# A change to a kernel

A Trainium2 kernel in raw Bass. Each change is traced through the code before it is run; then its result is given, and at the end why.

## The inputs

From the reference program:

~~~python
D_MODEL = 1024
BATCH = 1
SEQ = 256
DEPTH = 2
D_MIX = D_MODEL
SSM_WIDTH = D_MIX // 2
SSM_CH = 16
SSM_GROUPS = SSM_WIDTH // SSM_CH
SSM_STATE = 64
GM_WIDTH = D_MIX - SSM_WIDTH
GM_HEADS = 4
GM_HEAD_DIM = GM_WIDTH // GM_HEADS
GM_CHUNK = 128
D_FF = ((8 * D_MODEL // 3 + 127) // 128) * 128
IN_COLS = SSM_WIDTH + 2 * GM_WIDTH
EPS = 1e-6
DT_MIN = 1e-3
DT_MAX = 1e-1
kernel_name = "hybrid_s5_gmlp_macaron"
_drawn_inputs = setup_inputs
def setup_inputs(seed: int = 0) -> dict:
    key = jax.random.key(seed)
    ks = jax.random.split(key, 26)
    f32 = jnp.float32
    nrm = lambda k, shape, scale: scale * jax.random.normal(k, shape, f32)
    gain = lambda k, shape: 1.0 + 0.05 * jax.random.normal(k, shape, f32)
    n_idx = jnp.arange(SSM_STATE, dtype=f32)
    return {
        "x": jax.random.normal(ks[0], (BATCH, SEQ, D_MODEL), f32),
        "norm_ffn1": gain(ks[1], (DEPTH, D_MODEL)),
        "ffn1_w_in": nrm(ks[2], (DEPTH, D_MODEL, 2 * D_FF), D_MODEL ** -0.5),
        "ffn1_w_out": nrm(ks[3], (DEPTH, D_FF, D_MODEL), D_FF ** -0.5),
        "norm_mix": gain(ks[4], (DEPTH, D_MODEL)),
        "mix_w_in": nrm(ks[5], (DEPTH, D_MODEL, IN_COLS), D_MODEL ** -0.5),
        "ssm_a_re": -0.5 + nrm(ks[6], (DEPTH, SSM_GROUPS, SSM_STATE), 0.01),
        "ssm_a_im": math.pi * n_idx + nrm(ks[7], (DEPTH, SSM_GROUPS, SSM_STATE), 0.01),
        "ssm_log_dt": jax.random.uniform(ks[8], (DEPTH, SSM_GROUPS), f32,
                                         math.log(DT_MIN), math.log(DT_MAX)),
        "ssm_b_re": nrm(ks[9], (DEPTH, SSM_GROUPS, SSM_STATE, SSM_CH), (2 * SSM_CH) ** -0.5),
        "ssm_b_im": nrm(ks[10], (DEPTH, SSM_GROUPS, SSM_STATE, SSM_CH), (2 * SSM_CH) ** -0.5),
        "ssm_c_re": nrm(ks[11], (DEPTH, SSM_GROUPS, SSM_CH, SSM_STATE), (2 * SSM_STATE) ** -0.5),
        "ssm_c_im": nrm(ks[12], (DEPTH, SSM_GROUPS, SSM_CH, SSM_STATE), (2 * SSM_STATE) ** -0.5),
        "ssm_d": nrm(ks[13], (DEPTH, SSM_GROUPS, SSM_CH), 1.0),
        "ssm_glu_w": nrm(ks[14], (DEPTH, SSM_GROUPS, SSM_CH, 2 * SSM_CH), SSM_CH ** -0.5),
        "ssm_glu_b": nrm(ks[15], (DEPTH, SSM_GROUPS, 2 * SSM_CH), 0.02),
        "gm_v_gain": gain(ks[16], (DEPTH, GM_WIDTH)),
        "gm_w_s": nrm(ks[17], (DEPTH, GM_HEADS, GM_CHUNK, GM_CHUNK), 0.5 * GM_CHUNK ** -0.5),
        "gm_b_s": 1.0 + nrm(ks[18], (DEPTH, GM_HEADS, GM_CHUNK), 0.1),
        "gain_ssm_out": gain(ks[19], (DEPTH, SSM_WIDTH)),
        "gain_gm_out": gain(ks[20], (DEPTH, GM_WIDTH)),
        "mix_w_out": nrm(ks[21], (DEPTH, D_MIX, D_MODEL), D_MIX ** -0.5),
        "norm_ffn2": gain(ks[22], (DEPTH, D_MODEL)),
        "ffn2_w_in": nrm(ks[23], (DEPTH, D_MODEL, 2 * D_FF), D_MODEL ** -0.5),
        "ffn2_w_out": nrm(ks[24], (DEPTH, D_FF, D_MODEL), D_FF ** -0.5),
        "norm_final": gain(ks[25], (D_MODEL,)),
    }
def setup_inputs(seed=0):
    import zlib
    import numpy as np
    out = dict(_drawn_inputs(seed))
    spreads = {}
    factors = {'ssm_a_re': 200.0,
     'ssm_glu_b': 2.83,
     'gm_v_gain': 5.142,
     'norm_ffn2': 2.919,
     'ssm_a_im': 26.688,
     'ssm_log_dt': 26.976,
     'ssm_b_re': 35.792,
     'ssm_b_im': 36.144,
     'ssm_c_re': 36.472,
     'ssm_c_im': 36.96}
    for name, (base, spread) in spreads.items():
        noise = np.random.default_rng([zlib.crc32(name.encode()), seed]).standard_normal(out[name].shape)
        drawn = base * np.exp(spread * noise) if base else spread * noise
        out[name] = __import__('jax').numpy.asarray(drawn.astype(out[name].dtype))
    for name, factor in factors.items():
        out[name] = (out[name] * factor).astype(out[name].dtype)
    return out
~~~

## The kernel

This version passes the check below. Parts that the changes do not touch are left out, as marked.

~~~python
import itertools
import math
from contextlib import ExitStack
import numpy as np
import concourse.bass as bass
from concourse import mybir
F32 = mybir.dt.float32
F32R = mybir.dt.float32r
I32 = mybir.dt.int32
ALU = mybir.AluOpType
ACT = mybir.ActivationFunctionType
AXX = mybir.AxisListType.X
DEPTH, L, D, P = 2, 256, 1024, 128
FF = 2816
KT = D // P
FT = FF // P
UB = FF // 256
# ... lines 18 to 21 left out
HEADS = 4
EPS = 1e-6
RAW, RING = 3, 4
# ... lines 25 to 27 left out
DN2 = UP2 + 4 * UB
HALVES = DN2 + FT
UPS, DNS = (UP1, UP2), (DN1, DN2)
GAIN_OUT = 3 * KT * DEPTH
GAINS = GAIN_OUT + 2 * 4 * DEPTH
PREP = 6
LOADS, LATE = 9, 3
# ... lines 35 to 56 stand in the diff
GATES_AT = [{last_half(p, b) + 4: b for b in range(UB)} for p in range(2 * DEPTH)]
QUADRANT = (0, 2, 1, 3)
# ... lines 59 to 66 stand in the diff
    return 3 * (4 * l + a)
def norm_no(l, i):
    return 3 * l + i
def banks_of_stages():
    roles, out = (0, 1, 2, 3), {}
    for l in range(DEPTH):
        for stage in ("ffn1", "mix", "ffn2"):
            out[l, stage] = roles
            c0, c1, t0, t1 = roles
# ... lines 76 to 78 left out
ROLES = banks_of_stages()
FIN = (512, 640)
END_BANK = 2 * ROLES[DEPTH - 1, "ffn2"][0]
def build(nc, a, out):
    stack = ExitStack()
    with stack:
        def sb(name, shape, dt=F32):
            return stack.enter_context(nc.sbuf_tensor(name, shape, dt))
        def sem(name):
            return stack.enter_context(nc.semaphore(name))
        with ExitStack() as first_use:
            h_hi = first_use.enter_context(nc.sbuf_tensor("h_hi", [P, FT, L], F32R))
            h_lo = first_use.enter_context(nc.sbuf_tensor("h_lo", [P, FT, L], F32R))
# ... lines 92 to 99 left out
        with ExitStack() as first_use:
            bp = first_use.enter_context(nc.sbuf_tensor("bp", [P, 2, NQ // 2, T, 2, CH], F32))
            b_raw = first_use.enter_context(nc.sbuf_tensor("b_raw", [P, 2, NQ, CH], F32))
        with ExitStack() as second_use:
            h_re = second_use.enter_context(nc.sbuf_tensor("h_re", [P, NQ, NC + 1], F32))
            h_im = second_use.enter_context(nc.sbuf_tensor("h_im", [P, NQ, NC + 1], F32))
# ... lines 106 to 111 stand in the diff
            sinn = first_use.enter_context(nc.sbuf_tensor("sinn", [P, NQ, NC], F32))
            decay = first_use.enter_context(nc.sbuf_tensor("decay", [P, NQ, NC], F32))
            gw = first_use.enter_context(nc.sbuf_tensor("gw", [P, HEADS, 2, P], F32))
            ws_raw = first_use.enter_context(nc.sbuf_tensor("ws_raw", [P, HEADS, P], F32))
# ... lines 116 to 120 left out
        s_hi = sb("s_hi", [P, 2, 2048], F32R)
        with ExitStack() as last_use:
            xg = [last_use.enter_context(nc.sbuf_tensor(f"xg{t}", [P, D], F32)) for t in range(2)]
        s_lo = sb("s_lo", [P, 2, 2048], F32R)
        hs_lo = sb("hs_lo", [P, 6, 512], F32R)
        hs_hi_last = sb("hs_hi_last", [P, 512], F32R)
        sums_b = sb("sums_b", [P, 2, 2048])
        gfin_area = sb("gfin_area", [P, 2048])
        a21 = sb("a21", [P, 2, P])
# ... lines 130 to 133 left out
        with ExitStack() as second_use:
            areas = [second_use.enter_context(nc.sbuf_tensor(f"area{t}", [P, 2048], F32))[:, :] for t in range(2)]
        x_hi = sb("x_hi", [P, KT, L], F32R)
        x_lo = sb("x_lo", [P, KT, L], F32R)
        areas = [sums_b[:, 0, :], sums_b[:, 1, :]] + areas + [gfin_area[:, :]]
        gfin = gfin_area[:, 0:D]
# ... lines 140 to 145 stand in the diff
        ws_t = ws_raw
        ident = sb("ident", [P, P])
# ... lines 148 to 166 left out
        sums_a = sc[:].rearrange("p i q -> p (i q)")[:, 0:512].rearrange("p (i m) -> p i m", m=P)
# ... lines 168 to 174 left out
        bank = [stack.enter_context(nc.psum_tensor(f"bank{i}", [P, 512], F32)) for i in range(8)]
# ... lines 176 to 182 left out
        hi_done, lo_done, half_done = sem("hi_done"), sem("lo_done"), sem("half_done")
# ... lines 184 to 186 left out
        sil_done, hid_done, hT_done = sem("sil_done"), sem("hid_done"), sem("hT_done")
        hhi_done, hlo_done = sem("hhi_done"), sem("hlo_done")
        const_done, gain_t, gain_done = sem("const_done"), sem("gain_t"), sem("gain_done")
        pool_chain = sem("pool_chain")
        small_done, bp_done, prep_mm, prep_ev = sem("small_done"), sem("bp_done"), sem("prep_mm"), sem("prep_ev")
        pick_done = sem("pick_done")
        msb_done, ktw_done, tables_done, gw_full = sem("msb_done"), sem("ktw_done"), sem("tables_done"), sem("gw_full")
        ku_done = sem("ku_done")
        zs_done, u_done, e_done = sem("zs_done"), sem("u_done"), sem("e_done")
# ... lines 196 to 208 left out
        a21_done, sa_done, sahi_done, salo_done = sem("a21_done"), sem("sa_done"), sem("sahi_done"), sem("salo_done")
        sb_done, p1_done, fold_done = sem("sb_done"), sem("p1_done"), sem("fold_done")
        s_full = [sem(f"s_full{i}") for i in range(5)]
        shi_done, slo_done, seven_done = sem("shi_done"), sem("slo_done"), sem("seven_done")
# ... lines 213 to 219 left out
            g = (i * DEPTH + l) * KT + k
            return gains[:, g:g + 1]
# ... lines 222 to 235 stand in the diff
            c0, _, t0, t1_ = ROLES[l, stage_of(2 * j)]
            if b == UB - 1:
                return bank[2 * c0]
            return bank[2 * (t1_ if b in (2, 3, 6, 7) else t0) + b % 2]
        def gate_bank(l, i, f):
            c0, c1, _, _ = ROLES[l, "mix"]
            return bank[2 * (c0, c1)[i // 2] + i % 2][:, f * L:f * L + L]
        def stage_of(i):
            return ("ffn1", "mix", "ffn2")[i]
# ... lines 245 to 248 left out
        def _(sp):
# ... lines 250 to 268 left out
            def load_rows(l, c, w, k):
                s = room(l, c)
                src = w[l, k * P:(k + 2) * P, :].rearrange("(t p) m -> p t m", p=P)
                sp.dma_start(raw[:, s, :].rearrange("p (t m) -> p t m", t=2), src).then_inc(raw_full[s], 32)
            def load_in(l, j, kk):
                s = room(l, IN // 2 + 2 * j + kk)
                col = (0, 1024, 512)[j]
                src = a["mix_w_in"][l, kk * 512:kk * 512 + 512, col:col + 512].rearrange("(t p) m -> p t m", p=P)
                sp.dma_start(raw[:, s, :].rearrange("p (t m) -> p t m", t=4), src).then_inc(raw_full[s], 32)
            def load_seven(l, c, w, k):
                s = room(l, c)
                src = w[l, k * P:(k + 2) * P, :].rearrange("(t p) m -> p t m", p=P)
# ... lines 281 to 301 stand in the diff
                if p == 0:
                    load_up(l, j, w_in, 0, 1)
                    load_up(l, j, w_in, 1, 1)
# ... lines 305 to 312 stand in the diff
                            else:
                                sp.wait_ge(half_done, half(l, 0))
# ... lines 315 to 317 left out
                    if j == 0 and b == 3:
                        load_late(l)
# ... lines 320 to 333 stand in the diff
            def load_gains():
# ... lines 335 to 337 left out
                for i, name in enumerate(("gain_ssm_out", "gain_gm_out")):
                    first = GAIN_OUT + i * 4 * DEPTH
# ... lines 340 to 393 left out
        def _(pe):
# ... lines 395 to 481 left out
            def hidden_turn(l, j, b):
                f = 2 * l + j
                pe.wait_ge(hid_done, 2 * UB * f + 2 * b + 2)
                if b > 3:
                    pe.wait_ge(hlo_done, UB * f + b // 4 * 4)
                for ft in range(2):
                    for h in range(2):
                        c = ft * L + h * P
                        ins = nc.tensor.transpose(hidden_bank(l, j, b)[:, c:c + P],
                                                  hid[:, b % 4, h, ft * P:ft * P + P], ident[:, :])
                ins.then_inc(hT_done, 1)
# ... lines 493 to 499 left out
            def rows_half(s, a_hi, a_lo, pairs, first, last):
                return rows_part(s, a_hi, a_lo, pairs, first, last, ((0, 0), (0, 1), (1, 0), (1, 1)))
            def last_rows(l, h, a_of, pairs, c, t):
                tok, w = slice(t * P, t * P + P), slice(c * 512, c * 512 + 512)
                for q in range(2):
                    s = half(l, h + q) % RING
                    a_hi, a_lo = a_of(q)
# ... lines 507 to 512 left out
            def end_rows(l, h, pairs):
                for c, t, n in ((0, 0, 512), (1, 0, 512), (0, 1, 512), (1, 1, 256)):
                    tok, w = slice(t * P, t * P + P), slice(c * 512, c * 512 + n)
                    for q in range(END_ROWS):
                        if c == t == 0:
                            pe.wait_ge(lo_done, half(l, h + q) + 1)
                        s, k = half(l, h + q) % RING, FT - END_ROWS + q
# ... lines 520 to 526 stand in the diff
                          w_hi[:, s, 768:1024], w_lo[:, s, 768:1024], q == 0, q == END_ROWS - 1).then_inc(half_done, 1)
            def stage_end(l, h, a_of, pairs, nxt, prep=None):
                for q in range(2):
                    pe.wait_ge(lo_done, half(l, h + q) + 1)
# ... lines 531 to 573 left out
            def prep_groups(p, m, o_w, o_x, o_m):
# ... lines 575 to 585 left out
                for i in range(2):
                    for r in range(2):
                        for q in range(4):
                            n = 2 * m + i
                            ins = mm(o_x[32 * q:32 * q + 32, i * T * CH:(i + 1) * T * CH],
                                     cw[:, r, n * 4 + q, 0, :, :].rearrange("p g c -> p (g c)"),
# ... lines 592 to 599 stand in the diff
                        tok = slice(t * P, t * P + P)
                        a_hi.append(h_hi[:, k + kk, tok])
# ... lines 602 to 609 stand in the diff
                    w = slice(b * 512, b * 512 + 512)
# ... lines 611 to 619 stand in the diff
                product(p1[:, :], a11, *plain(B11), first, last)
                product(c12[:, :], 4 + S4, *plain(B22), False, False)
                product(c11[:, :], a12, *plain(B21), False, False).then_inc(half_done, 2)
                pe.wait_ge(slo_done, m + 1)
                product(p5[:, :], 4 + S1, *summed(T1), first, last)
                product(p7[:, :], 4 + S3, *summed(T3), first, last)
                product(p6[:, :], 4 + S2, *summed(T2), first, last)
                product(c21[:, :], a22, *summed(T4), False, False).then_inc(seven_done, 1)
            def ffn(l, j):
                f = 2 * l + j
                c0, c1, t0, t1_ = ROLES[l, stage_of(2 * j)]
# ... lines 631 to 634 left out
                pairs = (t1_, c1)
                if j == 0:
                    pe.wait_ge(prep_ev, l * PREP + 2)
                pe.wait_ge(hid_done, 2 * UB * f + 2 * (UB - 2) + 2)
# ... lines 639 to 663 stand in the diff
                        m_turn(bank[2 * t0]).then_inc(prep_mm, 1)
                pe.wait_ge(hlo_done, UB * f + UB)
                if end:
                    end_rows(l, DNS[j] + FT - END_ROWS, pairs)
# ... lines 668 to 671 left out
            def in_block(l, b, part):
                c0, c1, t0, t1_ = ROLES[l, "mix"]
                for hh in part:
                    wide_half(l, 1, IN + 4 * b + hh, hh, b == 0, (c0, c1, c0)[b])
            def mix(l):
                c0, c1, t0, t1_ = ROLES[l, "mix"]
# ... lines 678 to 810 left out
                ffn(l, 1)
# ... lines 812 to 825 stand in the diff
                if l == DEPTH:
                    return
                n = half(l, h)
# ... lines 829 to 889 left out
            def gate(l, j, b):
                f = 2 * l + j
                pair = ROLES[l, stage_of(2 * j)][b % 2]
                act.wait_ge(half_done, half(l, UPS[j] + last_half(f, b)) + 1)
                if b == 0:
                    act.wait_ge(rstd_done, norm_no(l, 2 * j) + 1)
                if b > 1:
                    act.wait_ge(hid_done, 2 * UB * f + 2 * (b - 2) + 2)
                for t in range(2):
                    A(sil[:, b % 2, t, :], bank[2 * pair + t][:, 0:256], ACT.Silu,
# ... lines 900 to 921 stand in the diff
            def prep_c(p, o):
                act.wait_ge(prep_mm, p * PREP + 2)
                A(cd[:, 0, 0].rearrange("p q c -> p (q c)"), o[:, 0:256], ACT.Copy)
                A(cd[:, 0, 1].rearrange("p q c -> p (q c)"), o[:, 256:512], ACT.Copy, scale=-1.0).then_inc(prep_ev, 1)
            def prep_ws(p, o):
                act.wait_ge(prep_mm, p * PREP + 3)
# ... lines 928 to 941 left out
            def prep_groups(p, m, o_w, o_x, o_m):
                act.wait_ge(prep_mm, p * PREP + 4 + m)
                act.wait_ge(pick_done, 2)
                for i in range(2):
                    q = 8 * m + 4 * i
                    for b in range(2):
                        A(eb[:, q + b:q + 4:2], o_w[i].rearrange("p (k a m) -> p a k m", k=2, a=2), ACT.Copy,
                          scale=pick[:, b:b + 1])
# ... lines 950 to 954 left out
            def ffn(l, j):
                f = 2 * l + j
                c0, c1, t0, t1_ = ROLES[l, stage_of(2 * j)]
# ... lines 958 to 961 left out
                for h in range(4 if f else 5, 4 * UB + FT + 2):
# ... lines 963 to 979 stand in the diff
                            act.wait_ge(gain_t, 2)
                            A(gains[:, KT * DEPTH:GAINS], bank[2 * t1_ + 1][:, KT * DEPTH:GAINS],
                              ACT.Copy).then_inc(gain_done, 1)
# ... lines 983 to 1107 left out
        def _(dve):
            TT, TS, STT = nc.vector.tensor_tensor, nc.vector.tensor_scalar, nc.vector.scalar_tensor_tensor
            def split(l, h):
# ... lines 1111 to 1116 left out
                if seven_of(h) is not None:
                    if h % 2 == 0:
                        dve.wait_ge(hi_done, n + 2)
                        TT(w_lo[:, n % RING:n % RING + 2, :].rearrange("p s m -> p (s m)")[:, 0:1536], raw[:, s, 0:1536],
                           w_hi[:, n % RING:n % RING + 2, :].rearrange("p s m -> p (s m)")[:, 0:1536].bitcast(F32),
                           ALU.subtract).then_inc(lo_done, 2)
                    return
# ... lines 1124 to 1149 stand in the diff
                else:
                    dve.wait_ge(acc_done, sums(l, acc) + 2 * c + t + 1)
                xb = x[:, t, c * 512:c * 512 + 512]
                STT(xb, bank[2 * pair + t][:, :], scale, xb, ALU.mult, ALU.add).then_inc(x_done, 1)
            def x_rest(l, i, k):
                pair = ROLES[l, stage_of(i)][2 + k // 4]
                dve.wait_ge(xhi_done, 8 * norm_no(l, i) + k // 2 * 2 + 2)
                STT(x_lo[:, k, :], turned(pair, k % 4), gain_of(l, i, k), x_hi[:, k, :].bitcast(F32),
                    ALU.mult, ALU.subtract).then_inc(xlo_done, 1)
            def mean(n, t0=0, t1=2):
                STT(ms_c[:, t0:t1], ssq[:, t0:t1], EPS, ssq[:, 2 + t0:2 + t1], ALU.add, ALU.add).then_inc(ms_done, 1)
# ... lines 1161 to 1168 stand in the diff
                x_rest(l, i, 0)
                residual(before, acc, pairs[1], last_half, 1, 0, scales[0])
                residual(before, acc, pairs[1], last_half, 1, 1, scales[1])
# ... lines 1172 to 1205 left out
            def hidden(l, j, b):
# ... lines 1207 to 1210 left out
                if b > 3:
                    dve.wait_ge(hT_done, UB * f + b - 3)
                for t in range(2):
                    dve.wait_ge(sil_done, 2 * UB * f + 2 * b + t + 1)
# ... lines 1215 to 1248 stand in the diff
                TT(xb[0][0], xb[0][0], p1, ALU.add).then_inc(fold_done, 1)
                dve.wait_ge(fold_done, n + 4)
                STT(u3, p7[:, :], -0.5, u2, ALU.mult, ALU.add).then_inc(fold_done, 1)
                TT(xb[0][1], xb[0][1], u2, ALU.add).then_inc(fold_done, 1)
                dve.wait_ge(fold_done, n + 5)
                TT(xb[1][0], xb[1][0], u3, ALU.add).then_inc(fold_done, 1)
                TT(xb[1][1], xb[1][1], u3, ALU.add).then_inc(fold_done, 1)
            def ffn(l, j):
# ... lines 1257 to 1259 left out
                elif j == 0:
                    norm_in(l, 0, UPS[j], ACC_FFN2, (0.5, 0.5), DN2 + FT - 1)
                else:
                    norm_in(l, 2, UPS[j], ACC_SSM, (ors[:, 2:3], ors[:, 3:4]), OUT + KT - 1)
                for h in range(4 if f else 5, 4 * UB + FT + 1):
# ... lines 1265 to 1283 stand in the diff
                norm_in(l, 1, IN, ACC_FFN1, (0.5, 0.5), DN1 + FT - 1)
                for h in range(4, 7):
# ... lines 1286 to 1291 left out
                flat = "p q n -> p (q n)"
# ... lines 1293 to 1379 left out
            def end_gain(t, n, c0, c1):
                dve.wait_ge(x_done, residuals(DEPTH - 1, ACC_FFN2) + n)
# ... lines 1382 to 1388 stand in the diff
            end_residual(1, 0)
# ... lines 1390 to 1412 left out
        def _(pool):
# ... lines 1414 to 1480 left out
            def prep_rest(p):
# ... lines 1482 to 1553 left out
                def make_tables(n, last):
# ... lines 1555 to 1569 left out
                    if n == NC:
# ... lines 1571 to 1576 stand in the diff
                tt(dg, ident[96:128, 96:128].unsqueeze(1).broadcast_to([32, NQ, 32]),
# ... lines 1578 to 1580 left out
            def mix(l):
                c = slice(1, NC + 1)
                norm(norm_no(l, 1))
# ... lines 1584 to 1589 stand in the diff
                    nc.gpsimd.tensor_tensor(t1[:, q, :], t1[:, q, :], t3[:, q, :], ALU.add).then_inc(turn_done, 1)
                    pool.wait_ge(rot_done, l * 8 + 4 * hf + 4)
                    nc.gpsimd.tensor_tensor(t2[:, q, :], t2[:, q, :], h_re[:, q, c], ALU.subtract).then_inc(turn_done, 1)
                def state(hf):
                    q = slice(8 * hf, 8 * hf + 8)
                    pool.wait_ge(un_done, l * 8 + 4 * hf + 2)
                    nc.gpsimd.tensor_tensor(h_re[:, q, c], h_re[:, q, c], t2[:, q, :], ALU.subtract).then_inc(re_done, 1)
# ... lines 1597 to 1658 left out
~~~

## The check

Each version is built for the chip and then run in the instruction-level simulator with its race detector on. The run must end, and the outputs must be finite and agree with the reference within bounds. A version can fail by a data race, a semaphore race, a deadlock, NaN or inf, wrong values, a read of memory that it has not written, or a refusal by the build. The simulator fills memory that was never written with NaN and refuses most reads of bytes that still belong to an earlier tile. The race detector takes semaphore waits and drains, with what follows from them, as order. Queue order serves between TensorE's matmuls and transposes, except in the row-tile case below; on another engine it does not order a compute instruction's write after an earlier compute instruction's read, whatever the distance. It also counts as data races, when nothing orders them, two engines on one PSUM bank and 32-partition quadrant, reads included; two matmuls from different row tiles of one tiling mode into one bank and quadrant; and two Pool instructions in which different Q7 cores both read or both write the same 16 partitions, the cores being counted from each operand's start partition. A wait on an engine's compute instruction covers its earlier compute instructions. Most reads of SBUF or PSUM bytes last written under another tensor's name are refused, padding included.

## Change 1, to the kernel above

~~~diff
--- before.py
+++ after.py
@@ -35,22 +35,24 @@
 PREP_SMALL, PREP_C = 2, 6
 TURNS_AT = {4: (0, 1, 2, 3), 8: (4, 5, 6, 7)}
 HIDDEN_AT = (21, 22, 23, 24, 37, 38, 39, 40, 4 * UB + 5, 4 * UB + 6, 4 * UB + 7)
-GROUPS_AT = (11, 16)
+GROUPS_AT = (14, 17)
 SLOT_GM, SLOT_SSM = (4, 5, 6, 7), (0, 1, 4, 5)
 ACC_FFN1, ACC_GM, ACC_SSM, ACC_FFN2 = range(4)
 END_ROWS = 3
 FIRST = ((0, 0), (0, 1), (1, 0), (1, 1), (0, 2), (0, 3), (1, 2), (1, 3))
 def last_half(p, b):
     return 5 if p == b == 0 else 4 * b + 3
-SEVEN = (2, 3, 4, 5, 6, 7, 8)
-N7 = len(SEVEN)
-AREA = (0, 1, 0, 1, 4, 2, 3)
-LOAD_AT = (26, 28, 36, 38, 40, 4 * UB + 8, 4 * UB + 10)
-SUMS_AT = ((25, 25), (29, 29), (36, 36), (41, 41), (4 * UB + 3, 4 * UB + 3), (4 * UB + 5, 4 * UB + 6),
-           (4 * UB + 9, 4 * UB + 11))
-SPLIT_AT = (28, 31, 4 * UB + 9, 4 * UB + 11, 4 * UB + 13, 4 * UB + 15, 4 * UB + 17)
+ORDER = ((0, 1, 2, 3, 8, 9, 4, 5, 6, 7, 10), tuple(range(UB)))
+SEVEN = ((4, 5), (2, 3, 4, 5, 6, 7, 8))
+N7 = (len(SEVEN[0]), len(SEVEN[1]))
+AREA = ((2, 3), (0, 1, 0, 1, 4, 2, 3))
+LOAD_AT = ((4 * UB + 8, 4 * UB + 10), (26, 28, 36, 38, 40, 4 * UB + 8, 4 * UB + 10))
+SUMS_AT = (((4 * UB + 5, 4 * UB + 5), (4 * UB + 8, 4 * UB + 8)),
+           ((25, 25), (29, 29), (36, 36), (41, 41), (4 * UB + 3, 4 * UB + 3), (4 * UB + 5, 4 * UB + 6),
+            (4 * UB + 9, 4 * UB + 11)))
+SPLIT_AT = ((4 * UB + 7, 4 * UB + 11), (28, 31, 4 * UB + 9, 4 * UB + 11, 4 * UB + 13, 4 * UB + 15, 4 * UB + 17))
 TAIL_AT, TAIL = 4 * UB + 5, (8, 9, 10)
-FOLD_AT = 4 * UB + 2 * SEVEN[-1] + 5
+FOLD_AT = tuple(4 * UB + 2 * slots[-1] + 5 for slots in SEVEN)
 S3, S1, S2, S4 = range(4)
 T3, T1, T2, T4 = range(4)
 B11, B22, B21 = range(3)
@@ -59,8 +61,15 @@
 def half(l, h):
     return l * HALVES + h
 def seven_of(h):
-    slot = (h - DN2) // 2
-    return SEVEN.index(slot) if h >= DN2 and slot in SEVEN else None
+    for j in range(2):
+        if DNS[j] <= h < DNS[j] + FT and (h - DNS[j]) // 2 in SEVEN[j]:
+            return SEVEN[j].index((h - DNS[j]) // 2)
+    return None
+def seven_no(l, j, i):
+    return l * (N7[0] + N7[1]) + j * N7[0] + i
+def seven_tile(j, b):
+    slot = ORDER[j].index(b)
+    return SEVEN[j].index(slot) if slot in SEVEN[j] else None
 def residuals(l, a):
     return 4 * (4 * l + a)
 def sums(l, a):
@@ -106,6 +115,9 @@
         hs_hi = sb("hs_hi", [P, 5, 512], F32R)
         with ExitStack() as first_use:
             cw = first_use.enter_context(nc.sbuf_tensor("cw", [P, 2, NQ, T + 1, 2, CH], F32))
+            with ExitStack() as early:
+                e_hi = early.enter_context(nc.sbuf_tensor("e_hi", [P, 2048], F32R))
+                e_lo = early.enter_context(nc.sbuf_tensor("e_lo", [P, 2048], F32R))
             eb = first_use.enter_context(nc.sbuf_tensor("eb", [P, NQ, 2, P], F32))
             kt_w = first_use.enter_context(nc.sbuf_tensor("kt_w", [P, NQ, T, 32], F32))
             cosn = first_use.enter_context(nc.sbuf_tensor("cosn", [P, NQ, NC], F32))
@@ -140,6 +152,8 @@
         with ExitStack() as first_use:
             sil = first_use.enter_context(nc.sbuf_tensor("sil", [P, 2, 2, 256], F32))
         hs_end = sb("hs_end", [P, 2, 512], F32R)
+        with ExitStack() as second_use:
+            hs_first = second_use.enter_context(nc.sbuf_tensor("hs_first", [P, 4, 512], F32R))
         hid = sb("hid", [P, 4, 2, 256])
         junk = [sil[:, t].rearrange("p h m -> p (h m)") for t in range(2)]
         ws_p = cosn[:].rearrange("p q n -> p (q n)")[:, 0:HEADS * P].rearrange("p (i s) -> p i s", i=HEADS)
@@ -222,14 +236,32 @@
         def gain_out_of(l, kind, i):
             g = GAIN_OUT + (kind * DEPTH + l) * 4 + i
             return gains[:, g:g + 1]
-        def hs_hi_of(i):
+        def hs_hi_of(j, i):
+            if j == 0:
+                return hs_first[:, 2 * i, :]
             return hs_hi[:, i, :] if i < 5 else hs_hi_last[:, :] if i == 5 else hs_end[:, 0, :]
-        def hs_lo_of(i):
+        def hs_lo_of(j, i):
+            if j == 0:
+                return hs_first[:, 2 * i + 1, :]
             return hs_lo[:, i, :] if i < 6 else hs_end[:, 1, :]
-        def sums_full(m):
-            i = m % N7
-            uses = [q for q in range(N7) if AREA[q] == AREA[i]]
-            return s_full[AREA[i]], ((m // N7) * len(uses) + uses.index(i) + 1) * 32
+        def s_of(j, i):
+            if j:
+                return s_hi[:, i % 2, :], s_lo[:, i % 2, :]
+            if i == 0:
+                return e_hi[:, :], e_lo[:, :]
+            return x_hi[:].rearrange("p k c -> p (k c)"), x_lo[:].rearrange("p k c -> p (k c)")
+        def sums_scratch(j):
+            if j:
+                return sums_a, a21[:, :, :]
+            flat = sil[:].rearrange("p a t m -> p (a t m)")
+            return (flat[:, 0:4 * P].rearrange("p (i m) -> p i m", i=4),
+                    flat[:, 4 * P:6 * P].rearrange("p (i m) -> p i m", i=2))
+        def fold_area(j):
+            return areas[0] if j else areas[2]
+        def sums_full(l, j, i):
+            t = AREA[j][i]
+            before = l * (AREA[0] + AREA[1]).count(t) + (AREA[0].count(t) if j else 0)
+            return s_full[t], (before + AREA[j][:i + 1].count(t)) * 32
         def turned(pair, k):
             return bank[2 * pair + k // 2][:, (k % 2) * L:(k % 2) * L + L]
         def hidden_bank(l, j, b):
@@ -281,21 +313,21 @@
                 dst = raw[:, s, 0:1536].rearrange("p (q m) -> p q m", q=3)
                 sp.dma_start(dst[:, 0:3:2, :], src[:, :, 0:512]).then_inc(raw_full[s], 16)
                 sp.dma_start(dst[:, 1, :], src[:, 1, 512:1024]).then_inc(raw_full[s], 16)
-            def load_sums(l, h):
-                for i in range(N7):
-                    if LOAD_AT[i] == h:
-                        m = l * N7 + i
-                        if i == 0:
+            def load_sums(l, j, w, h):
+                for i in range(N7[j]):
+                    if LOAD_AT[j][i] == h:
+                        m = seven_no(l, j, i)
+                        if AREA[j][i] in (2, 3):
+                            sp.wait_ge(half_done, half(l, DNS[j]))
+                        elif i == 0:
                             sp.wait_ge(half_done, half(l, UP2) + 1)
-                        if i in (2, 3):
+                        elif i in (2, 3):
                             sp.wait_ge(slo_done, m - 1)
-                        if i > 4:
-                            sp.wait_ge(half_done, half(l, DN2))
-                        k = 2 * SEVEN[i]
-                        src = a["ffn2_w_out"][l, k * P:(k + 2) * P, :].rearrange("(t p) m -> p t m", p=P)
-                        dst = areas[AREA[i]].rearrange("p (t c m) -> p t c m", t=2, c=2)
+                        k = 2 * ORDER[j][SEVEN[j][i]]
+                        src = w[l, k * P:(k + 2) * P, :].rearrange("(t p) m -> p t m", p=P)
+                        dst = areas[AREA[j][i]].rearrange("p (t c m) -> p t c m", t=2, c=2)
                         for c in range(2):
-                            sp.dma_start(dst[:, :, 1 - c, :], src[:, :, c * 512:c * 512 + 512]).then_inc(s_full[AREA[i]], 16)
+                            sp.dma_start(dst[:, :, 1 - c, :], src[:, :, c * 512:c * 512 + 512]).then_inc(s_full[AREA[j][i]], 16)
             def load_ffn(l, j):
                 w_in, w_out = (a["ffn1_w_in"], a["ffn2_w_in"])[j], (a["ffn1_w_out"], a["ffn2_w_out"])[j]
                 p = 2 * l + j
@@ -305,8 +337,7 @@
                 for b in range(2 if p == 0 else 0, UB):
                     for kk in range(2):
                         load_up(l, j, w_in, b, kk)
-                        if j:
-                            load_sums(l, 4 * b + 2 * kk)
+                        load_sums(l, j, w_out, 4 * b + 2 * kk)
                         if j == 0 and b == 2 and kk == 0:
                             if l == 0:
                                 load_gains()
@@ -320,14 +351,13 @@
                     if j == 0 and 5 <= b < 9:
                         load_gate(l, b - 5)
                 for k in range(0, FT, 2):
-                    if j:
-                        load_sums(l, 4 * UB + k)
-                    if j and k // 2 in SEVEN:
-                        load_seven(l, (DNS[j] + k) // 2, w_out, k)
+                    load_sums(l, j, w_out, 4 * UB + k)
+                    if k // 2 in SEVEN[j]:
+                        load_seven(l, (DNS[j] + k) // 2, w_out, 2 * ORDER[j][k // 2])
                     else:
-                        load_rows(l, (DNS[j] + k) // 2, w_out, k)
+                        load_rows(l, (DNS[j] + k) // 2, w_out, 2 * ORDER[j][k // 2])
                 if p == 2 * DEPTH - 1:
-                    sp.wait_ge(slo_done, l * N7 + AREA.index(4) + 1)
+                    sp.wait_ge(slo_done, seven_no(l, j, AREA[j].index(4)) + 1)
                     sp.dma_start(gfin, a["norm_final"].unsqueeze(0).broadcast_to([P, D])).then_inc(gfin_full, 16)
             def small(dst, src, full=small_full):
                 sp.dma_start(dst, src).then_inc(full, 16)
@@ -520,7 +550,7 @@
                         ins = three(bank[2 * pairs[c] + t][:, 0:n], h_hi[:, k, tok], h_lo[:, k, tok],
                                     w_hi[:, s, w], w_lo[:, s, w], False, q == END_ROWS - 1)
                     ins.then_inc(acc_done, 1)
-                pe.wait_ge(p1_done, l + 1)
+                pe.wait_ge(p1_done, 2 * l + 2)
                 for q in range(END_ROWS):
                     s, k = half(l, h + q) % RING, FT - END_ROWS + q
                     three(bank[END_BANK][:, 0:256], h_hi[:, k, P:2 * P], h_lo[:, k, P:2 * P],
@@ -592,8 +622,8 @@
                                      bp[:, r, 2 * n + q // 2, :, q % 2, :],
                                      start=r == 0, stop=r == 1, tile_position=(0, 32 * q))
                 ins.then_inc(prep_mm, 1)
-            def seven_rows(l, i, h, k, pairs, extra):
-                s, n = half(l, h) % RING, (l * N7 + i) % 2
+            def seven_rows(l, j, i, h, k, pairs, extra):
+                s, (t_hi, t_lo) = half(l, h) % RING, s_of(j, i)
                 a_hi, a_lo = [], []
                 for kk in range(2):
                     for t in range(2):
@@ -602,8 +632,8 @@
                         a_lo.append(h_lo[:, k + kk, tok])
                 a11, _, a12, a22 = range(4)
                 for q in range(4):
-                    a_hi.append(hs_hi_of(i)[:, q * P:q * P + P])
-                    a_lo.append(hs_lo_of(i)[:, q * P:q * P + P])
+                    a_hi.append(hs_hi_of(j, i)[:, q * P:q * P + P])
+                    a_lo.append(hs_lo_of(j, i)[:, q * P:q * P + P])
                 def product(o, a_, b_hi, b_lo, first, last):
                     return three(o, a_hi[a_], a_lo[a_], b_hi, b_lo, first, last)
                 def plain(b):
@@ -611,9 +641,9 @@
                     return w_hi[:, s:s + 2, :].rearrange("p s m -> p (s m)")[:, w], w_lo[:, s:s + 2, :].rearrange("p s m -> p (s m)")[:, w]
                 def summed(b):
                     w = slice(b * 512, b * 512 + 512)
-                    return s_hi[:, n, w], s_lo[:, n, w]
-                first, last = i == 0, i == N7 - 1
-                m = l * N7 + i
+                    return t_hi[:, w], t_lo[:, w]
+                first, last = i == 0, i == N7[j] - 1
+                m = seven_no(l, j, i)
                 c11, c12, c21 = bank[2 * pairs[0]], bank[2 * pairs[1]], bank[2 * pairs[0] + 1]
                 p1, p5, p6, p7 = extra
                 pe.wait_ge(lo_done, half(l, h) + 2)
@@ -639,25 +669,28 @@
                 end = f == 2 * DEPTH - 1
                 for k in range(FT - (END_ROWS if end else 2)):
                     h = DNS[j] + k
-                    if j and k // 2 in SEVEN:
+                    b = ORDER[j][k // 2]
+                    if k // 2 in SEVEN[j]:
                         if k % 2 == 0:
-                            i = SEVEN.index(k // 2)
+                            i = SEVEN[j].index(k // 2)
+                            if j == 0:
+                                pe.wait_ge(prep_ev, l * PREP + 3)
                             pe.wait_ge(hlo_done, UB * f + UB)
-                            pe.wait_ge(salo_done, l * N7 + i + 1)
-                            seven_rows(l, i, h, k, pairs, (bank[2 * c0], bank[2 * c0 + 1], bank[2 * t0], bank[2 * t0 + 1]))
+                            pe.wait_ge(salo_done, seven_no(l, j, i) + 1)
+                            seven_rows(l, j, i, h, 2 * b, pairs, (bank[2 * c0], bank[2 * c0 + 1], bank[2 * t0], bank[2 * t0 + 1]))
                         continue
-                    pe.wait_ge(hlo_done, UB * f + k // 2 + 1)
+                    pe.wait_ge(hlo_done, UB * f + b + 1)
                     pe.wait_ge(lo_done, half(l, h) + 1)
-                    rows_half(half(l, h) % RING, h_hi[:, k, :], h_lo[:, k, :], pairs, k == 0, False).then_inc(half_done, 1)
+                    rows_half(half(l, h) % RING, h_hi[:, 2 * b + k % 2, :], h_lo[:, 2 * b + k % 2, :], pairs, k == 0, False).then_inc(half_done, 1)
                     if k == 1:
-                        for b in range(8, UB):
-                            hidden_turn(l, j, b)
+                        for tile in range(8, UB):
+                            hidden_turn(l, j, tile)
                         if j == 0:
                             prep_ws(l, bank[2 * c0 + 1])
                     if j == 0 and k in GROUPS_AT:
                         m = GROUPS_AT.index(k)
                         if m == 0:
-                            pe.wait_ge(hlo_done, UB * f + UB)
+                            pe.wait_ge(fold_done, 8 * f + 5)
                         prep_groups(l, m, (bank[2 * c0], bank[2 * c0 + 1]), bank[2 * t0 + 1], bank[2 * t0])
                     if j == 0 and k == FT - 3:
                         pe.wait_ge(prep_ev, l * PREP + PREP - 1)
@@ -812,14 +845,18 @@
         @block.scalar
         def _(act):
             A = nc.scalar.activation
-            def sums_split(l, h):
-                for i in range(N7):
-                    if SPLIT_AT[i] == h:
-                        m = l * N7 + i
+            def sums_split(l, j, h):
+                for i in range(N7[j]):
+                    if SPLIT_AT[j][i] == h:
+                        m = seven_no(l, j, i)
                         act.wait_ge(sb_done, 4 * m + 4)
-                        if m > 1:
+                        if j and i > 1:
                             act.wait_ge(seven_done, m - 1)
-                        A(s_hi[:, m % 2, :], areas[AREA[i]], ACT.Copy).then_inc(shi_done, 1)
+                        if j == 0 and i == 0 and l:
+                            act.wait_ge(e_done, 2 * l)
+                        if j == 0 and i == 1:
+                            act.wait_ge(slo_done, m)
+                        A(s_of(j, i)[0], areas[AREA[j][i]], ACT.Copy).then_inc(shi_done, 1)
             def split(l, h):
                 if h >= HALVES:
                     l, h = l + 1, h - HALVES
@@ -900,22 +937,28 @@
                       scale=rstd_c[:, t:t + 1]).then_inc(sil_done, 1)
             def hidden_hi(l, j, b):
                 act.wait_ge(hT_done, UB * (2 * l + j) + b + 1)
-                if j and b in SEVEN:
-                    m = l * N7 + SEVEN.index(b)
+                if seven_tile(j, b) is not None:
+                    m = seven_no(l, j, seven_tile(j, b))
+                    a_21 = sums_scratch(j)[1]
                     act.wait_ge(sa_done, 3 * m)
-                    A(a21[:, 0, :], hidden_bank(l, j, b)[:, P:2 * P], ACT.Copy)
-                    A(a21[:, 1, :], hidden_bank(l, j, b)[:, P:2 * P], ACT.Copy, scale=-1.0).then_inc(a21_done, 1)
+                    if j == 0:
+                        act.wait_ge(hid_done, 2 * UB * (2 * l + j + 1))
+                    A(a_21[:, 0, :], hidden_bank(l, j, b)[:, P:2 * P], ACT.Copy)
+                    A(a_21[:, 1, :], hidden_bank(l, j, b)[:, P:2 * P], ACT.Copy, scale=-1.0).then_inc(a21_done, 1)
                 A(h_hi[:, 2 * b:2 * b + 2, :].rearrange("p k c -> p (k c)"), hidden_bank(l, j, b)[:, :],
                   ACT.Copy).then_inc(hhi_done, 1)
-            def sums_hi(l, b):
-                m = l * N7 + SEVEN.index(b)
+            def sums_hi(l, j, b):
+                i = seven_tile(j, b)
+                m = seven_no(l, j, i)
                 act.wait_ge(sa_done, 3 * m + 3)
-                if m % N7 == 6:
+                if j == 0:
+                    act.wait_ge(hT_done, UB * (2 * l + j + 1))
+                elif i == 6:
                     act.wait_ge(hid_done, 2 * UB * (2 * l + 2))
-                A(hs_hi_of(m % N7), sums_a.rearrange("p i m -> p (i m)"), ACT.Copy).then_inc(sahi_done, 1)
+                A(hs_hi_of(j, i), sums_scratch(j)[0].rearrange("p i m -> p (i m)"), ACT.Copy).then_inc(sahi_done, 1)
             def first_product(l, j):
-                act.wait_ge(seven_done, l * N7 + N7)
-                A(sums_b[:, 0, 0:512], bank[2 * ROLES[l, "ffn2"][0]][:, :], ACT.Copy, scale=0.5).then_inc(p1_done, 1)
+                act.wait_ge(seven_done, seven_no(l, j, N7[j]))
+                A(fold_area(j)[:, 0:512], bank[2 * ROLES[l, stage_of(2 * j)][0]][:, :], ACT.Copy, scale=0.5).then_inc(p1_done, 1)
             def prep_small(p, o):
                 act.wait_ge(prep_mm, p * PREP + 1)
                 A(sv[:, :], o[:, 0:76], ACT.Copy).then_inc(prep_ev, 1)
@@ -963,17 +1006,17 @@
                     if h in GATES_AT[f]:
                         gate(l, j, GATES_AT[f][h])
                     split(l, UPS[j] + h)
-                    if j:
-                        sums_split(l, h)
-                    if j and h < TAIL_AT and h - 1 in HIDDEN_AT and HIDDEN_AT.index(h - 1) in SEVEN:
-                        sums_hi(l, HIDDEN_AT.index(h - 1))
+                    sums_split(l, j, h)
+                    if not (j and h >= TAIL_AT):
+                        if h - 1 in HIDDEN_AT and seven_tile(j, HIDDEN_AT.index(h - 1)) is not None:
+                            sums_hi(l, j, HIDDEN_AT.index(h - 1))
+                        if h in HIDDEN_AT:
+                            hidden_hi(l, j, HIDDEN_AT.index(h))
                     if j and h == TAIL_AT:
                         for b in TAIL:
                             hidden_hi(l, j, b)
-                        sums_hi(l, TAIL[0])
-                    elif h in HIDDEN_AT and not (j and h > TAIL_AT):
-                        hidden_hi(l, j, HIDDEN_AT.index(h))
-                    if j and h == FOLD_AT:
+                        sums_hi(l, j, TAIL[0])
+                    if h == FOLD_AT[j]:
                         first_product(l, j)
                     if j == 0:
                         if f == 0 and h == 4 * PREP_SMALL + 5:
@@ -1124,26 +1167,26 @@
                 dve.wait_ge(hi_done, n + 1)
                 TT(w_lo[:, n % RING, :], raw[:, s, (n % 2) * 1024:(n % 2) * 1024 + 1024],
                    w_hi[:, n % RING, :].bitcast(F32), ALU.subtract).then_inc(lo_done, 1)
-            def sums_make(l, h):
-                for i in range(N7):
-                    m = l * N7 + i
-                    q = areas[AREA[i]].rearrange("p (i m) -> p i m", i=4)
-                    if SUMS_AT[i][0] == h:
-                        dve.wait_ge(*sums_full(m))
+            def sums_make(l, j, h):
+                for i in range(N7[j]):
+                    m = seven_no(l, j, i)
+                    q = areas[AREA[j][i]].rearrange("p (i m) -> p i m", i=4)
+                    if SUMS_AT[j][i][0] == h:
+                        dve.wait_ge(*sums_full(l, j, i))
                         TT(q[:, T1, :], q[:, 0, :], q[:, T1, :], ALU.subtract).then_inc(sb_done, 1)
                         dve.wait_ge(sb_done, 4 * m + 1)
                         TT(q[:, T3, :], q[:, 0, :], q[:, 2, :], ALU.subtract).then_inc(sb_done, 1)
-                    if SUMS_AT[i][1] == h:
+                    if SUMS_AT[j][i][1] == h:
                         dve.wait_ge(sb_done, 4 * m + 2)
                         TT(q[:, T2, :], q[:, 2, :], q[:, T1, :], ALU.subtract).then_inc(sb_done, 1)
                         dve.wait_ge(sb_done, 4 * m + 3)
                         TT(q[:, T4, :], q[:, 3, :], q[:, T2, :], ALU.subtract).then_inc(sb_done, 1)
-            def sums_split(l, h):
-                for i in range(N7):
-                    if SPLIT_AT[i] == h:
-                        m = l * N7 + i
-                        dve.wait_ge(shi_done, m + 1)
-                        TT(s_lo[:, m % 2, :], areas[AREA[i]], s_hi[:, m % 2, :].bitcast(F32), ALU.subtract).then_inc(slo_done, 1)
+            def sums_split(l, j, h):
+                for i in range(N7[j]):
+                    if SPLIT_AT[j][i] == h:
+                        t_hi, t_lo = s_of(j, i)
+                        dve.wait_ge(shi_done, seven_no(l, j, i) + 1)
+                        TT(t_lo, areas[AREA[j][i]], t_hi.bitcast(F32), ALU.subtract).then_inc(slo_done, 1)
             def residual(l, acc, pair, last_half, c, t, scale):
                 if c and t:
                     dve.wait_ge(half_done, half(l, last_half) + 1)
@@ -1161,8 +1204,10 @@
             def norm_in(l, i, h, acc, scales, last_half):
                 pairs = ROLES[l, stage_of(i)]
                 before = l - 1 if i == 0 else l
+                if acc == ACC_FFN1:
+                    dve.wait_ge(fold_done, 8 * (2 * before + 1))
                 if acc == ACC_FFN2:
-                    dve.wait_ge(fold_done, 8 * before + 8)
+                    dve.wait_ge(fold_done, 8 * (2 * before + 2))
                 residual(before, acc, pairs[0], last_half, 0, 0, scales[0])
                 residual(before, acc, pairs[0], last_half, 0, 1, scales[1])
                 split(l, h + 1)
@@ -1215,34 +1260,35 @@
                     STT(hid[:, b % 4, t, :], bank[2 * pair + t][:, 256:512], rstd_c[:, t:t + 1], sil[:, b % 2, t, :],
                         ALU.mult, ALU.mult).then_inc(hid_done, 1)
             def hidden_lo(l, j, b):
-                if j and b in SEVEN:
-                    m = l * N7 + SEVEN.index(b)
+                if seven_tile(j, b) is not None:
+                    m = seven_no(l, j, seven_tile(j, b))
+                    s_a, a_21 = sums_scratch(j)
                     tiles = hidden_bank(l, j, b)[:, :].rearrange("p (i m) -> p i m", i=4)
                     dve.wait_ge(a21_done, m + 1)
                     if m > 0:
                         dve.wait_ge(salo_done, m)
                     dve.wait_ge(hhi_done, UB * (2 * l + j) + b + 1)
-                    TT(sums_a[:, 0:2, :], tiles[:, 0:4:3, :], a21[:, :, :], ALU.subtract).then_inc(sa_done, 1)
+                    TT(s_a[:, 0:2, :], tiles[:, 0:4:3, :], a_21, ALU.subtract).then_inc(sa_done, 1)
                     dve.wait_ge(sa_done, 3 * m + 1)
-                    TT(sums_a[:, S2, :], sums_a[:, S1, :], tiles[:, 0, :], ALU.subtract).then_inc(sa_done, 1)
+                    TT(s_a[:, S2, :], s_a[:, S1, :], tiles[:, 0, :], ALU.subtract).then_inc(sa_done, 1)
                     dve.wait_ge(sa_done, 3 * m + 2)
-                    TT(sums_a[:, S4, :], tiles[:, 2, :], sums_a[:, S2, :], ALU.subtract).then_inc(sa_done, 1)
+                    TT(s_a[:, S4, :], tiles[:, 2, :], s_a[:, S2, :], ALU.subtract).then_inc(sa_done, 1)
                 dve.wait_ge(hhi_done, UB * (2 * l + j) + b + 1)
                 TT(h_lo[:, 2 * b:2 * b + 2, :].rearrange("p k c -> p (k c)"), hidden_bank(l, j, b)[:, :],
                    h_hi[:, 2 * b:2 * b + 2, :].rearrange("p k c -> p (k c)").bitcast(F32),
                    ALU.subtract).then_inc(hlo_done, 1)
-            def sums_lo(l, b):
-                m = l * N7 + SEVEN.index(b)
-                dve.wait_ge(sahi_done, m + 1)
-                TT(hs_lo_of(m % N7), sums_a.rearrange("p i m -> p (i m)"), hs_hi_of(m % N7).bitcast(F32),
+            def sums_lo(l, j, b):
+                i = seven_tile(j, b)
+                dve.wait_ge(sahi_done, seven_no(l, j, i) + 1)
+                TT(hs_lo_of(j, i), sums_scratch(j)[0].rearrange("p i m -> p (i m)"), hs_hi_of(j, i).bitcast(F32),
                    ALU.subtract).then_inc(salo_done, 1)
             def fold(l, j):
-                c0, c1, t0, t1_ = ROLES[l, "ffn2"]
+                c0, c1, t0, t1_ = ROLES[l, stage_of(2 * j)]
                 p5, p6, p7 = bank[2 * c0 + 1], bank[2 * t0], bank[2 * t0 + 1]
-                p1, u2, u3 = (sums_b[:, 0, i * 512:i * 512 + 512] for i in range(3))
+                p1, u2, u3 = (fold_area(j)[:, i * 512:i * 512 + 512] for i in range(3))
                 xb = [[x[:, t, c * 512:c * 512 + 512] for c in range(2)] for t in range(2)]
-                n = 8 * l
-                dve.wait_ge(p1_done, l + 1)
+                n = 8 * (2 * l + j)
+                dve.wait_ge(p1_done, 2 * l + j + 1)
                 STT(u2, p6[:, :], 0.5, p1, ALU.mult, ALU.add).then_inc(fold_done, 1)
                 STT(xb[0][1], p5[:, :], 0.5, xb[0][1], ALU.mult, ALU.add).then_inc(fold_done, 1)
                 STT(xb[1][1], p5[:, :], 0.5, xb[1][1], ALU.mult, ALU.add).then_inc(fold_done, 1)
@@ -1265,19 +1311,18 @@
                     if h in GATES_AT[f]:
                         hidden(l, j, GATES_AT[f][h])
                     split(l, UPS[j] + h)
-                    if j:
-                        sums_split(l, h)
-                    if j and h < TAIL_AT and h - 1 in HIDDEN_AT and HIDDEN_AT.index(h - 1) in SEVEN:
-                        sums_lo(l, HIDDEN_AT.index(h - 1))
+                    sums_split(l, j, h)
+                    if not (j and h >= TAIL_AT):
+                        if h - 1 in HIDDEN_AT and seven_tile(j, HIDDEN_AT.index(h - 1)) is not None:
+                            sums_lo(l, j, HIDDEN_AT.index(h - 1))
+                        if h in HIDDEN_AT:
+                            hidden_lo(l, j, HIDDEN_AT.index(h))
                     if j and h == TAIL_AT:
                         for b in TAIL:
                             hidden_lo(l, j, b)
-                        sums_lo(l, TAIL[0])
-                    elif h in HIDDEN_AT and not (j and h > TAIL_AT):
-                        hidden_lo(l, j, HIDDEN_AT.index(h))
-                    if j:
-                        sums_make(l, h)
-                    if j and h == FOLD_AT:
+                        sums_lo(l, j, TAIL[0])
+                    sums_make(l, j, h)
+                    if h == FOLD_AT[j]:
                         fold(l, j)
             def mix(l):
                 c0, c1, t0, t1_ = ROLES[l, "mix"]
@@ -1382,7 +1427,7 @@
                 TT(xg[t][:, c0:c1], x[:, t, c0:c1], gfin[:, c0:c1], ALU.mult).then_inc(xg_done, 1)
             dve.wait_ge(gfin_full, 16)
             first_sum = sums(DEPTH - 1, ACC_FFN2)
-            dve.wait_ge(fold_done, 8 * DEPTH)
+            dve.wait_ge(fold_done, 8 * 2 * DEPTH)
             dve.wait_ge(acc_done, first_sum + 1)
             end_residual(0, 0)
             dve.wait_ge(acc_done, first_sum + 2)
@@ -1571,6 +1616,7 @@
                         copy(decay[:, :, :], spread(S(29), NC))
                         nc.gpsimd.memset(decay[:, :, 0:1], 0.0).then_inc(tables_done, 1)
                 make_tables(1, NC)
+            def prep_tail(p):
                 pool.wait_ge(tables_done, p + 1)
                 pool.wait_ge(prep_ev, p * PREP + PREP)
                 dg = pt1[96:128, :].rearrange("p (q c) -> p q c", c=32)
@@ -1584,6 +1630,7 @@
                 pool.wait_ge(half_done, half(l, DN1 + FT - 1) + 1)
                 link(nc.gpsimd.memset(h_re[:, :, 0:1], 0.0))
                 nc.gpsimd.memset(h_im[:, :, 0:1], 0.0).then_inc(ku_done, 1)
+                prep_tail(l)
                 for hf in range(2):
                     q = slice(8 * hf, 8 * hf + 8)
                     pool.wait_ge(rot_done, l * 8 + 4 * hf + 2)
~~~

### Trace

1. Hunks in order.
- Constants: `GROUPS_AT` becomes (14, 17). `ORDER`, `SEVEN`, `AREA`, `LOAD_AT`, `SUMS_AT`, `SPLIT_AT`, `FOLD_AT` are indexed by `j`; ffn1 gets slots 4, 5.
- `seven_of`, `seven_no`, `seven_tile`: 9 groups a layer.
- `e_hi`, `e_lo` are allocated and freed just before `eb`; `hs_first` just before `hid`.
- Helpers `s_of`, `sums_scratch` (`sil`), `fold_area`, `sums_full`.
- SP: `load_sums` for both `j`; rows follow `ORDER`; `slo_done` index.
- PE: `p1_done` 2l+2; `seven_rows` in ffn1 on banks 2c0, 2c0+1, 2t0, 2t0+1; waits on `prep_ev` and `fold_done`.
- ACT and DVE: `sums_split`, `hidden_hi`/`hidden_lo`, `sums_hi`/`sums_lo`, `first_product`, `fold` for both `j`; `fold_done` counts double.
- Pool: the end of `prep_rest` becomes `prep_tail`, called in `mix` after the two memsets.

2. Numbers. UB = 11, 4·UB = 44. For j = 0: slots 4, 5 hold blocks 8, 9; loads at 52, 54; sums at 49, 52; splits at 51, 55; fold at 44+10+5 = 59. `seven_no`: layer 0 gives 0, 1 and 2..8; layer 1 gives 9, 10 and 11..17.

3. `sums_full` counts. Area 2 is used once per `j`: 32 and 64 in layer 0, 96 and 128 in layer 1. Each load gives 2×16. Area 0, layer 1, i = 0: before = 2, target 96, after two loads in layer 0. The targets match the increments.

4. Which bytes are `areas[2]` and `areas[3]`? They are 8 KiB each and are freed just before `x_hi` and `x_lo` (8·256·4 = 8 KiB each), so they lie over them.
- Can the load overwrite operands of the up matmuls? `sp.wait_ge(half_done, half(l, DNS[j]))` holds it until all up halves end.
- i = 0: area 2 splits into `e_hi`, `e_lo`.
- i = 1: ACT writes `x_hi` over area 2 after `slo_done >= m`, the last DVE read of area 2. DVE reads area 3 and writes `x_lo` on the same elements.
- PE reads both under the names that wrote them, after `slo_done >= m + 1`.
- `first_product` writes area 2 after `seven_done >= 2`, which covers PE's reads of `x_hi`.
- `norm_in` waits `fold_done >= 8` before the residuals. The later ACT write of `x_hi` is left out.

5. `e_hi`/`e_lo` over `eb`. Pool's `q = slice(8 * hf, 8 * hf + 8)` gives NQ = 16, so `eb` is 16·2·128·4 = 16 KiB, the size of the pair. `prep_groups` writes `eb` after `prep_mm >= 4`, which PE raises at k = 14, after the seven-product reads at k = 8. In layer 1 the write of `e_hi` waits `e_done >= 2`. The increments of `e_done` are left out.

6. `hs_first` over `hid`, 8 KiB each. `sums_hi` waits `hT_done >= 11` (f = 0), the last transpose that reads `hid`. `sums_lo` follows `sahi_done`. The next `hid` write follows `sil_done`, and `gate` waits on an ffn2 `half_done`. Both directions are ordered.

7. Scratch in `sil`. The a21 copy into columns 512:768 waits `hid_done >= 22`, DVE's last read of `sil`. For m = 1 it waits `sa_done >= 3`. DVE rewrites the sums after `salo_done >= 1`, which follows ACT's read through `sahi_done`. No access here is left open.

8. PSUM. Blocks 8, 9, 10 sit in banks 2t0, 2t0+1, 2c0; `prep_ws` uses 2c0+1. PE waits `hlo_done >= 11` and `prep_ev >= 3` before overwriting them. `prep_groups` reuses all four from k = 14 on, after `fold_done >= 5`. Increments 1 to 3 read p6 and p5, and increment 5 reads p7. ACT's read of 2c0 precedes `p1_done`, on which `fold` waits. The threshold 5 is exactly sufficient.

9. Is there a cycle of waits?
- DVE at h = 49 waits for the area 2 load. SP issues it at k = 8, after the chunk for halves 50, 51. With RAW = 3 that chunk reuses the slot of halves 44, 45, already split. `room` is left out; ffn2 has this load at 52 against sums at 49 too.
- DVE at h = 52 waits for the load at k = 10, behind the chunk that reuses the slot of halves 46, 47.
- PE at k = 14 (half 58) waits for the fold at h = 59. With RING = 4, half 59 needs half 55 finished, at k = 10.
- The steps at which ACT runs `prep_ws` and `prep_groups` are left out.
The printed lines form no cycle.

10. Values. Weight rows `2 * ORDER[j][k // 2]` match `h_hi[:, 2 * b + k % 2, :]`. Slot 10 maps to block 10, so the last two rows keep their place. k = 0 starts the accumulators; `first` at i = 0 starts the four extra banks. The fold's 0.5 matches ffn1's residual scale.

11. Pool neighbours of the moved block. Before the change the order was:
`nc.gpsimd.memset(decay[:, :, 0:1], 0.0).then_inc(tables_done, 1)`, then `pool.wait_ge(tables_done, p + 1)`, then `tt(dg, ident[96:128, 96:128]...)`. That wait is Pool waiting on its own last instruction, so all earlier Pool work was ordered before `tt`.
The new order is `link(memset(h_re...))`, then `memset(h_im[:, :, 0:1], 0.0).then_inc(ku_done, 1)`, then `prep_tail(l)`.
Is the `h_im` memset ordered before `tt(dg, ...)`?
- `tables_done >= l + 1` was raised in `prep_rest`, before the memset, and does not cover it.
- `prep_ev >= 6l + 6` comes from ACT in the preparation of ffn1; no printed line makes it follow `ku_done`.
- The memset is not wrapped in `link` and raises only `ku_done`, on which no printed Pool line waits.
The memset starts at partition 0 and spans 128, so cores 6 and 7 write partitions 96..127. `dg = pt1[96:128, :]` starts at 96, so cores 0 and 1 write the same partitions. The Trainium skill, GPSIMD Engine Reference, states that consecutive Pool instructions are no barrier between Q7 cores, each core starting the next instruction once its own share is done. The check counts two Pool instructions in which different cores write the same 16 partitions as a race. The bodies of `tt` and `link` are left out. On the printed lines the pair is adjacent and unordered, first in `mix(0)`.

12. After `prep_tail`, Pool waits `rot_done` before writing `t1` on all partitions; whether that follows `tt` depends on lines left out. The scope in which `tt` is defined is also left out.

13. Weighing. The new ffn1 buffers, banks and semaphore counts close on printed waits, and all new tensors overlay existing ones. The open fault is step 11: the move left the self-wait on `tables_done` covering nothing recent, and the missing order does not depend on the schedule. A deadlock from ACT's unprinted placement of `prep_groups` would come earlier but has no printed support. The forecast is a data race on Pool between the `h_im` memset and the write of `dg` in layer 0.

Verdict before the run: it fails with a data race (chance of passing: 24 in 100).

### Result

The version failed with a data race.

~~~text
RaceCondition: Serialization hazard (Pool instruction with Q7 core 6 writing SBUF partitions 96-111 then Pool instruction with Q7 core 0 writing SBUF partitions 96-111): the earlier instruction is Pool instruction #272 and engine Pool is only synchronized with Pool instructions through #271 when the current instruction issues; two Q7 cores both reading, or both writing, the same 16 SBUF partitions at the same time can corrupt data and hang the Pool engine (seen on trn2 hardware). Make the Pool engine wait for the earlier instruction's completion before it issues the current one.
Earlier instruction:
I-9532 :  PL Memset wait:S[pool_chain]>=1 out=[dt.float32@h_im_set:[[1040, 128], [65, 16]]] mode=Const constant=0  update:S[ku_done]++1
Current instruction:
I-9535 :  PL TensorTensor wait:S[prep_ev]>=6 out=[dt.float32@pt1_set+49152:[[512, 32], [1, 512]]] in=[dt.float32@ident_set+12384:[[128, 32], [0, 16], [1, 32]], dt.float32@sv_set+7344:[[76, 32], [1, 16], [0, 32]]] op=AluOpType.mult  update:S[pool_chain]++1
~~~

## Trying a fix

Step 11 found it: Pool #272, I-9532, is the `h_im` memset, raising only `ku_done`; I-9535 is `tt(dg, ...)`, and Pool is covered through #271. A linked `pt1` memset supplies the self-wait without guessing `ku_done`'s count, and `tt` overwrites its rows 96..127.

~~~diff
--- before.py
+++ after.py
@@ -1631,4 +1631,5 @@
                 link(nc.gpsimd.memset(h_re[:, :, 0:1], 0.0))
                 nc.gpsimd.memset(h_im[:, :, 0:1], 0.0).then_inc(ku_done, 1)
+                link(nc.gpsimd.memset(pt1[:, 0:1], 0.0))
                 prep_tail(l)
                 for hf in range(2):
~~~

The new memset starts at partition 0 like the `h_im` one, so cores keep their partitions. The message shows that `link` puts a `pool_chain` wait on what follows; waiting on the new memset covers #272 too. New risk is small: `tt` already writes `pt1` here, though only on rows 96..127. Larger is a hidden fault: the tail's left-out last lines against the `t1` writes after `rot_done`, or something in ffn2 or layer 1. Passing is somewhat likelier than not. Chance of passing: 60 in 100.

The patched version passed the check.

The run confirms that the added order removes the reported hazard and that nothing later fails the check; the patched version was not run on a chip. It cures the fault. That `link` makes Pool wait afterwards was inferred from the message, since its body is left out. It gives up any overlap of the `h_im` memset with the moved block and adds a write outside `dg`. That column 0 of `pt1` holds nothing needed on rows 0..95 at that point rests on left-out lines; the run that passed bears it out. The printed code shows no second place to mend.

## Why change 1 failed

The rule comes from the check and the message: two Pool instructions in which different Q7 cores both read, or both write, the same 16 partitions need a completion wait or an explicit drain between them, even on different tensors. Before the change, the self-wait on `tables_done` stood just behind the `decay` memset and covered all earlier Pool work.

The message reports corruption and hangs on trn2 hardware. This kernel was not run on a chip.

The trace in hindsight. The forecast before the run was right, and step 11 decided it.

Step 11 rested on the left-out bodies of `tt` and `link`; the message shows that the multiply itself carries only the wait on `prep_ev >= 6`, and how far Pool was synchronized. Steps 4, 5, 9 and 12 rested on left-out lines (the later `x_hi` write, `e_done`, `room`, ACT's placement of `prep_groups`, `rot_done`, the scope of `tt`). The patched version passed, so in the simulator none of these hid a race, a deadlock or an undefined name.

To carry over. When a Pool block is moved, check that a wait before it still covers every earlier Pool instruction in which a different Q7 core reads the same 16 partitions that the block reads, or writes the same 16 partitions that it writes. The cores are counted from each operand's start partition, and the tensors may differ. A wait on a later Pool compute instruction covers the earlier ones too.
